# A change to a kernel

A Trainium2 kernel in raw Bass. Each change is traced through the code before it is run; then its result is given, and at the end why.

## The inputs

From the reference program:

~~~python
D_MODEL = 2048
BATCH = 1
SEQ = 256
DEPTH = 1
HEAD_DIM = 128
N_ATT_HEADS = 8
N_KV_GROUPS = 2
HEADS_PER_GROUP = N_ATT_HEADS // N_KV_GROUPS
ATT_WIDTH = N_ATT_HEADS * HEAD_DIM
KV_WIDTH = N_KV_GROUPS * HEAD_DIM
N_CONV_GROUPS = 8
CONV_WIDTH = N_CONV_GROUPS * HEAD_DIM
MIX_WIDTH = ATT_WIDTH + CONV_WIDTH
N_MIX_GROUPS = N_ATT_HEADS + N_CONV_GROUPS
N_BRANCH = 3
CMP_BLOCK = 32
CMP_STRIDE = 16
CMP_HIDDEN = 512
SLC_BLOCK = 64
N_SELECT = 16
WINDOW = 512
Q_BLOCK = 128
CONV_K = 3
PEER_HEADS = 8
N_KEYS = 128
N_EXPERTS = N_KEYS * N_KEYS
PEER_QDIM = 256
PEER_HALF = PEER_QDIM // 2
PEER_TOPK = 16
TOKEN_CHUNK = 128
ALPHA = (2.0 * DEPTH) ** 0.25
BETA = (8.0 * DEPTH) ** -0.25
LN_EPS = 1e-5
RMS_EPS = 1e-6
NEG_INF = -1e30
FORCE_BONUS = 1e4
SPLIT_SIZES = (ATT_WIDTH, KV_WIDTH, KV_WIDTH, KV_WIDTH, KV_WIDTH, KV_WIDTH, KV_WIDTH,
               N_ATT_HEADS * N_BRANCH, CONV_WIDTH, CONV_WIDTH, CONV_WIDTH)
IN_WIDTH = sum(SPLIT_SIZES)
def setup_inputs(seed: int = 0) -> dict:
    key = jax.random.key(seed)
    ks = jax.random.split(key, 24)
    L, D = DEPTH, D_MODEL
    nrm = lambda k, shape, sc: jax.random.normal(k, shape, jnp.float32) * sc
    col_scale = np.concatenate([
        np.ones(ATT_WIDTH), np.ones(KV_WIDTH), np.full(KV_WIDTH, BETA), np.ones(KV_WIDTH),
        np.full(KV_WIDTH, BETA), np.ones(KV_WIDTH), np.full(KV_WIDTH, BETA),
        np.ones(N_ATT_HEADS * N_BRANCH), np.full(CONV_WIDTH, BETA), np.ones(CONV_WIDTH),
        np.ones(CONV_WIDTH)]).astype(np.float32)
    return {
        'x': nrm(ks[0], (BATCH, SEQ, D), 1.0),
        'w_in': nrm(ks[1], (L, D, IN_WIDTH), D ** -0.5) * jnp.asarray(col_scale),
        'cmp_k_pos': nrm(ks[2], (L, CMP_BLOCK, HEAD_DIM), 0.1),
        'cmp_k_w1': nrm(ks[3], (L, CMP_BLOCK * HEAD_DIM, CMP_HIDDEN), (CMP_BLOCK * HEAD_DIM) ** -0.5),
        'cmp_k_b1': nrm(ks[4], (L, CMP_HIDDEN), 0.01),
        'cmp_k_w2': nrm(ks[5], (L, CMP_HIDDEN, HEAD_DIM), CMP_HIDDEN ** -0.5),
        'cmp_v_pos': nrm(ks[6], (L, CMP_BLOCK, HEAD_DIM), 0.1),
        'cmp_v_w1': nrm(ks[7], (L, CMP_BLOCK * HEAD_DIM, CMP_HIDDEN), (CMP_BLOCK * HEAD_DIM) ** -0.5),
        'cmp_v_b1': nrm(ks[8], (L, CMP_HIDDEN), 0.01),
        'cmp_v_w2': nrm(ks[9], (L, CMP_HIDDEN, HEAD_DIM), CMP_HIDDEN ** -0.5),
        'conv_w': nrm(ks[10], (L, CONV_K, CONV_WIDTH), 0.5),
        'head_norm_g': 1.0 + nrm(ks[11], (L, MIX_WIDTH), 0.02),
        'w_out': nrm(ks[12], (L, MIX_WIDTH, D), BETA * MIX_WIDTH ** -0.5),
        'ln1_g': 1.0 + nrm(ks[13], (L, D), 0.02),
        'ln1_b': nrm(ks[14], (L, D), 0.01),
        'w_query': nrm(ks[15], (L, D, PEER_HEADS * PEER_QDIM), D ** -0.5),
        'sub_keys': nrm(ks[16], (L, PEER_HEADS, 2, N_KEYS, PEER_HALF), PEER_HALF ** -0.5),
        'expert_u': nrm(ks[17], (L, N_EXPERTS, D), D ** -0.5),
        'expert_v': nrm(ks[18], (L, N_EXPERTS, D), BETA),
        'ln2_g': 1.0 + nrm(ks[19], (L, D), 0.02),
        'ln2_b': nrm(ks[20], (L, D), 0.01),
    }
def setup_inputs(seed=0):
    import zlib
    import numpy as np
    out = dict(_drawn_inputs(seed))
    spreads = {}
    factors = {'cmp_k_pos': 3.051, 'cmp_k_b1': 31.207, 'cmp_v_b1': 2.96, 'ln2_g': 8.508, 'ln2_b': 16.746}
    for name, (base, spread) in spreads.items():
        noise = np.random.default_rng([zlib.crc32(name.encode()), seed]).standard_normal(out[name].shape)
        drawn = base * np.exp(spread * noise) if base else spread * noise
        out[name] = __import__('jax').numpy.asarray(drawn.astype(out[name].dtype))
    for name, factor in factors.items():
        out[name] = (out[name] * factor).astype(out[name].dtype)
    return out
~~~

## The kernel

This version passes the check below. Parts that the changes do not touch are left out, as marked.

~~~python
import concourse.bass as bass
from concourse import mybir
F32 = mybir.dt.float32
F32R = mybir.dt.float32r
BF16 = mybir.dt.bfloat16
U32 = mybir.dt.uint32
ALU = mybir.AluOpType
ACT = mybir.ActivationFunctionType
AX = mybir.AxisListType
P = 128
D = 2048
SEQ = 256
KC = D // P
# ... lines 14 to 21 left out
B0 = U0 + CONV_W
C0 = B0 + CONV_W
NCMP = (SEQ - 32) // 16 + 1
# ... lines 25 to 33 stand in the diff
RMS_EPS = 1e-6
MASKED = 1e30
SLOPES = [2.0 ** (-8.0 * (h + 1) / NH) for h in range(NH)]
S_KV = 0
S_CMP = S_KV + 16
S_GRP = S_CMP + 64
# ... lines 40 to 60 stand in the diff
        n = 2 if dt is BF16 else 4
        for s in shape[1:]:
            n *= s
        if offset is None:
            offset, top[0] = top[0], top[0] + (n + 31) // 32 * 32
        assert offset + n <= nc.sbuf_usable_end, name
        return nc.alloc_sbuf_tensor_at(name, shape, dt, offset=offset)
    K = 1024
    o_act = top[0]
    act_hi = at("act_hi", [P, KC, SEQ], F32R)
    act_lo = at("act_lo", [P, KC, SEQ], F32R)
# ... lines 72 to 83 stand in the diff
    pos = [oc + 64 * K]
    def tmp(name, shape, dt=F32):
        n = 4
# ... lines 87 to 90 left out
        assert pos[0] <= oc + 112 * K, name
# ... lines 92 to 151 left out
    qp = at("qp", [P, 2, 2, SEQ], F32, oc + 48 * K)
    scores = at("scores", [P, 16, 2, NKEY], F32, oc + 112 * K)
    rpos = [oc + 104 * K]
    def rtmp(name, shape, dt=F32):
        n = 4
        for s in shape[1:]:
            n *= s
        t = at(name, shape, dt, rpos[0])
# ... lines 160 to 166 stand in the diff
    t_idf = rtmp("t_idf", [P, 2, TOPK])
    cand = rtmp("cand", [P, 16, 16])
    cand2 = rtmp("cand2", [P, 16, 16])
# ... lines 170 to 218 stand in the diff
            n *= s
        names_ = "abc"[:len(shape)]
        if len(shape) == 1:
            return bank[i][:, 0:n]
        return bank[i][:, 0:n].rearrange("p (%s) -> p %s" % (" ".join(names_), " ".join(names_)),
                                         **dict(zip(names_, shape)))
# ... lines 225 to 227 left out
    def _(sp):
        def load_w(c, src, after):
            if after is not None:
                sp.wait_ge(S["lo_done"], after)
# ... lines 232 to 234 left out
        def load_x(q):
            sp.dma_start(xh[:, :, 512 * q:512 * q + 512], x_v[:, :, 512 * q:512 * q + 512]).then_inc(s_x[q], 16)
# ... lines 237 to 242 left out
        with sp.Fori(0, NG) as g:
            for t in range(10):
                for hh in range(2):
                    c = 2 * t + hh
                    after = S_GRP + GRP_SLOTS * g + 4 * (c - 3) if c >= 4 else 4 + 4 * c + (S_GRP + GRP_SLOTS - 16) * g
                    if t < 2:
                        sp.wait_ge(S["lo_done"], after)
                        for b in range(2):
                            src = kv_v[t, bass.ds(g, 1), b].rearrange("g p k c -> p k (g c)")
                            sp.dma_start(w_ring[:, c % 4, :, 128 * b:128 * b + 128],
                                         src[:, 8 * hh:8 * hh + 8, :]).then_inc(s_w[c % 4], 16)
                        continue
                    col = (0, 256, C0, U0, B0, C0 + 256, U0 + 256, B0 + 256)[t - 2] + 512 * g
                    load_w(c, win_v[:, 8 * hh:8 * hh + 8, bass.ds(col, 256)], after)
        for s0, view in ((S_OUT, wout_v), (S_Q, wq_v)):
            with sp.Fori(0, 4) as j:
                for c in range(4):
# ... lines 260 to 296 stand in the diff
        nc.gpsimd.memset(ident[:, :], 0.0)
        pool.drain()
        nc.gpsimd.affine_select(out=ident[:, :], in_=ident[:, :], compare_op=ALU.not_equal, fill=1.0,
                                base=0, pattern=[[-1, P]], channel_multiplier=1).then_inc(S["s_ident"], 1)
# ... lines 301 to 305 left out
        nc.gpsimd.memset(scc[:, :, :], 0.0)
        nc.gpsimd.memset(validc[:, :, :], 1.0)
        nc.gpsimd.memset(kc_all[:, :, :], 0.0)
# ... lines 309 to 315 stand in the diff
        pool.drain()
        nc.gpsimd.tensor_scalar(distc[:, :, :], distc[:, :, :], -15.5, None, ALU.add)
        nc.gpsimd.affine_select(out=dist1[:, :], in_=dist1[:, :], compare_op=ALU.is_ge, fill=MASKED,
                                base=128, pattern=[[-1, 256]], channel_multiplier=1)
        nc.gpsimd.affine_select(out=dist0[:, :], in_=dist0[:, :], compare_op=ALU.is_ge, fill=MASKED,
                                base=0, pattern=[[-1, 128]], channel_multiplier=1)
        pool.drain()
        nc.gpsimd.affine_select(out=distc[:, :, :], in_=distc[:, :, :], compare_op=ALU.is_ge, fill=MASKED,
                                base=-31, pattern=[[128, 2], [-16, 16]], channel_multiplier=1)
        nc.gpsimd.affine_select(out=validc[:, :, :], in_=validc[:, :, :], compare_op=ALU.is_ge, fill=0.0,
                                base=-31, pattern=[[128, 2], [-16, 16]], channel_multiplier=1)
        pool.drain()
        pool.nop().then_inc(S["s_const"], 1)
        for i in range(16):
            if i < 4:
                pool.wait_ge(s_w[i], 32)
            else:
                pool.wait_ge(S["lo_done"], S_CMP + 4 * (i - 3))
            pool.dma_start(w1_ring[:, i % 4, :, :], w1_v[i // 8][:, 4 * (i % 8):4 * (i % 8) + 4, :]
                           ).then_inc(s_w1[i % 4], 16)
        pool.wait_ge(S["lo_done"], S_CMP + 64)
        pool.dma_start(ln_g[:, :], ln1_g.partition_broadcast(P).rearrange("p a d -> p (a d)")).then_inc(S["s_lnrow"], 16)
# ... lines 338 to 367 stand in the diff
            for c in range(lo, hi):
                pe.wait_ge(S["lo_done"], s + c + 1)
                r = c % 4
                for kk in range(2):
                    k = 2 * c + kk
                    for b in range(2):
                        o = bank[acc][:, 256 * b:256 * b + 256]
                        half = slice(128 * b, 128 * b + 128)
# ... lines 376 to 387 left out
                ins.then_inc(S["slot_used"], 1)
# ... lines 389 to 493 left out
            tile("V", 1, s + 8)
# ... lines 495 to 543 left out
        for n in range(4):
            for i in range(4):
                ins = nc.tensor.transpose(bank[4 + n][:, 128 * i:128 * i + 128], skeys[:, 4 * n + i, :], ident[:, :])
            ins.then_inc(S["sk_mm"], 1)
        def scores_of(h, b):
            pe.wait_ge(S["acc_act"], 6 * NG + h + 1)
            for t in range(2):
                for c in range(2):
                    ins = nc.tensor.matmul(bank[2 + b][:, 256 * t + 128 * c:256 * t + 128 * c + 128],
# ... lines 553 to 555 left out
            ins.then_inc(S["score_mm"], 1)
        def odd_tile(j):
            tile("T", 1, S_Q + 16 * j + 8, 0, 4)
            pe.wait_ge(S["sk_ok"], 4)
            scores_of(2 * j, 0)
            tile("T", 1, S_Q + 16 * j + 8, 4, 8)
        odd_tile(0)
        with pe.Fori(1, 4) as j:
            pe.wait_ge(S["acc_act"], 6 * NG + 2 * j - 1)
            tile("T", 0, S_Q + 16 * j, 0, 2)
# ... lines 566 to 662 stand in the diff
            (prow[0:24, :], conv_w[0].rearrange("j (b c) -> (j b) c", c=P)),
            (prow[24:40, :], head_norm_g[0].rearrange("(b c) -> b c", c=P)),
# ... lines 665 to 670 left out
        for dst, src in small:
            act.dma_start(dst, src).then_inc(S["s_small"], 16)
        for kv in range(2):
            act.dma_start(w2[:, kv, :, :], (cmp_k_w2, cmp_v_w2)[kv][0].rearrange("(m p) d -> p m d", p=P)
                           ).then_inc(S["s_cw2"], 16)
        def hi_w(s, c, n):
            for q in range(c, c + n):
                if q % 4 == 0:
                    act.wait_ge(s_w[(q // 4) % 4], s_count(s, q))
                if not (isinstance(s, int) and s + q < 4):
                    act.wait_ge(S["slot_used"], s + q - 3)
                src = w_ring[:, (q // 4) % 4, 2 * (q % 4):2 * (q % 4) + 2, :].rearrange("p k c -> p (k c)")
                nc.scalar.activation(w_hi[:, q % 4, :], src, ACT.Copy).then_inc(S["hi_done"], 1)
# ... lines 684 to 829 left out
        def sub_keys_out():
            for n in range(4):
                act.wait_ge(S["sk_mm"], n + 1)
                nc.scalar.activation(skT[:, 4 * n:4 * n + 4, :].rearrange("p a n -> p (a n)"), bank[4 + n][:, :],
                                     ACT.Copy).then_inc(S["sk_ok"], 1)
# ... lines 835 to 845 left out
        def q_body(j, last):
            hi_w(S_Q + 16 * j, 4, 2)
            score_out(2 * j - 1, 1)
            hi_w(S_Q + 16 * j, 6, 2)
            q_rest(j, last)
# ... lines 851 to 922 stand in the diff
        def lo_w(s, c, n):
            for q in range(c, c + n):
                dve.wait_ge(S["hi_done"], s + q + 1)
                src = w_ring[:, (q // 4) % 4, 2 * (q % 4):2 * (q % 4) + 2, :].rearrange("p k c -> p (k c)")
                V.tensor_tensor(w_lo[:, q % 4, :], src, w_hi[:, q % 4, :].bitcast(F32), ALU.subtract
                                ).then_inc(S["lo_done"], 1)
        def transpose_lo(n0, u):
            dve.wait_ge(S["tr_hi"], n0 + u + 1)
            V.tensor_tensor(act_lo[:, 2 * u:2 * u + 2, :], bview(4 + u % 4, 2, SEQ),
                            act_hi[:, 2 * u:2 * u + 2, :].bitcast(F32), ALU.subtract).then_inc(S["tr_lo"], 1)
# ... lines 933 to 1122 left out
        def mean_rstd(st, mv, rs_, done_var, done_std):
            dve.drain()
            for t in range(2):
                V.bn_aggr(mv[:, t, :], st[:, t, :, :])
            dve.drain().then_inc(done_var, 1)
            dve.wait_ge(done_std, 1)
            V.reciprocal(rs_[:, :], rs_[:, :])
            dve.drain()
        def norm_cols(buf, mv, rs_, g_row, b_row, q, ready, tiles=(0, 1)):
            cols = slice(512 * q, 512 * q + 512)
            for t in tiles:
                V.scalar_tensor_tensor(buf[:, t, cols], buf[:, t, cols], mv[:, t, 0:1], g_row[:, cols],
                                       ALU.subtract, ALU.mult)
            dve.drain()
            for t in tiles:
                ins = V.scalar_tensor_tensor(buf[:, t, cols], buf[:, t, cols], rs_[:, t:t + 1], b_row[:, cols],
                                             ALU.mult, ALU.add)
            ins.then_inc(ready, 1)
        mean_rstd(lnst, lnmv, lnrs, S["var_ok"], S["std_ok"])
        dve.wait_ge(S["s_lnrow"], 32)
        norm_cols(xh, lnmv, lnrs, ln_g, ln_b, 0, S["ln1_done"])
        norm_cols(xh, lnmv, lnrs, ln_g, ln_b, 1, S["ln1_done"])
        for u in range(8):
            transpose_lo(8, u)
            if u >= 4:
                lo_w(S_Q, u, 1)
            if u in (1, 3):
                norm_cols(xh, lnmv, lnrs, ln_g, ln_b, 2 + u // 2, S["ln1_done"])
        lo_w(S_Q, 8, 12)
# ... lines 1152 to 1347 stand in the diff
        'expert_v', 'ln2_g', 'ln2_b']
def kernel(**inputs):
# ... lines 1350 to 1363 left out
~~~

## The check

Each version is built for the chip and then run in the instruction-level simulator with its race detector on. The run must end, and the outputs must be finite and agree with the reference within bounds. A version can fail by a data race, a semaphore race, a deadlock, NaN or inf, wrong values, a read of memory that it has not written, or a refusal by the build. The simulator fills memory that was never written with NaN and refuses most reads of bytes that still belong to an earlier tile.

## Change 1, to the kernel above

~~~diff
--- before.py
+++ after.py
@@ -25,9 +25,10 @@
 CHID = 512
 NKEY = 128
 TOPK = 16
+NU = 16
+RU = 8
+RV = 8
 PH = 8
-ET = 128
-HALF = ET // 2
 ALPHA = 2.0 ** 0.25
 SCALE = HD ** -0.5
 LN_EPS = 1e-5
@@ -40,21 +41,15 @@
 GRP_SLOTS = 80
 S_OUT = S_GRP + NG * GRP_SLOTS
 S_Q = S_OUT + 64
-S_U = S_Q + 64
-S_V = S_U + 4 * ET
 def build(nc, x, w_in, cmp_k_pos, cmp_k_w1, cmp_k_b1, cmp_k_w2, cmp_v_pos, cmp_v_w1, cmp_v_b1, cmp_v_w2,
           conv_w, head_norm_g, w_out, ln1_g, ln1_b, w_query, sub_keys, expert_u, expert_v, ln2_g, ln2_b, out):
-    h_spill = nc.dram_tensor("h_spill", (SEQ, D), F32).ap()
     x_v = x[0].rearrange("(t p) d -> p t d", p=P)
     out_v = out[0].rearrange("(t p) d -> p t d", p=P)
-    h_v = h_spill.rearrange("(t p) d -> p t d", p=P)
     win_v = w_in[0].rearrange("(k p) c -> p k c", p=P)
     kv_v = w_in[0][:, KV0 + 512:GATE0].rearrange("(k p) (b v g c) -> v g b p k c", p=P, b=2, v=2, g=NG)
     wout_v = w_out[0].rearrange("(k p) c -> p k c", p=P)
     wq_v = w_query[0].rearrange("(k p) c -> p k c", p=P)
     w1_v = [w[0].rearrange("(j p) c -> p j c", p=P) for w in (cmp_k_w1, cmp_v_w1)]
-    eu_v = expert_u[0].rearrange("(t p) d -> t p d", p=P)
-    ev_v = expert_v[0].rearrange("(q e p) (c d) -> q c p e d", e=2, p=P, c=2)
     base = (nc.sbuf_base + 63) // 64 * 64
     top = [base]
     def at(name, shape, dt, offset=None):
@@ -72,12 +67,9 @@
     w_hi = at("w_hi", [P, 4, 512], F32R)
     w_lo = at("w_lo", [P, 4, 512], F32R)
     o_ring = top[0]
-    u_ring = at("u_ring", [P, 2, D], F32)
-    v_ring = at("v_ring", [P, 2, 2, 1024], F32, o_ring)
     w_ring = at("w_ring", [P, 4, 8, 256], F32, o_ring)
-    coef = at("coef", [P, ET, SEQ], F32)
     oc = o_ring + 16 * K
-    end_coef = oc + 128 * K
+    top[0] = oc + 128 * K
     xh = at("xh", [P, 2, D], F32, oc + 16 * K)
     mix_hi = at("mix_hi", [P, KC, SEQ], F32R, oc + 32 * K)
     mix_lo = at("mix_lo", [P, KC, SEQ], F32R, oc + 48 * K)
@@ -160,7 +152,6 @@
         rpos[0] += (n + 31) // 32 * 32
         assert rpos[0] <= oc + 112 * K, name
         return t
-    rs = rtmp("rs", [P, 2, NKEY])
     rs2 = rtmp("rs2", [P, 2, NKEY])
     t_val = rtmp("t_val", [P, 2, TOPK])
     t_idx = rtmp("t_idx", [P, 2, TOPK], U32)
@@ -170,49 +161,47 @@
     b_idx = rtmp("b_idx", [P, TOPK], U32)
     b_ij = rtmp("b_ij", [P, 2, TOPK], U32)
     b_ijf = rtmp("b_ijf", [P, 2, TOPK])
-    b_val = rtmp("b_val", [P, TOPK])
     eq = rtmp("eq", [P, 2, TOPK, 16])
     b_id = rtmp("b_id", [P, 2, TOPK])
-    iota16 = rtmp("iota16", [P, 16])
-    g_rest = rtmp("g_rest", [P, SEQ])
-    picks = at("picks", [P, 3, 16, TOPK], F32, oc + 96 * K)
-    picks_t = at("picks_t", [P, 3, 2, PH, TOPK], F32, oc + 99 * K)
-    psum_k = at("psum_k", [P, 16], F32, oc + 102 * K)
-    res = at("res", [P, 2, D], F32, o_act)
-    c_hi = at("c_hi", [P, 4, SEQ], F32R, o_act + 16 * K)
-    c_lo = at("c_lo", [P, 4, SEQ], F32R, o_act + 20 * K)
-    l2st = at("l2st", [P, 2, 4, 6], F32, o_act + 24 * K)
-    l2mv = at("l2mv", [P, 2, 2], F32, o_act + 25 * K)
-    l2rs = at("l2rs", [P, 2], F32, o_act + 25 * K + 64)
-    l2shift = at("l2shift", [P, 1], F32, o_act + 25 * K + 96)
-    eps2 = at("eps2", [P, 2], F32, o_act + 25 * K + 128)
-    ln2g_sb = at("ln2g_sb", [P, D], F32, oc)
-    ln2b_sb = at("ln2b_sb", [P, D], F32, oc + 8 * K)
+    eid = at("eid", [P, NU, TOPK], U32, oc + 96 * K)
+    b_val = at("b_val", [P, NU, TOPK], F32, oc + 97 * K)
+    g_exp = at("g_exp", [P, NU, TOPK], F32, oc + 98 * K)
+    u_dot = at("u_dot", [P, NU, TOPK], F32, oc + 99 * K)
+    u_act = at("u_act", [P, NU, TOPK], F32, oc + 100 * K)
+    gate = at("gate", [P, NU, TOPK], F32, oc + 101 * K)
+    n_max = at("n_max", [P, NU], F32, oc + 102 * K)
+    g_sum = at("g_sum", [P, NU], F32, oc + 102 * K + 64)
+    g_inv = at("g_inv", [P, NU], F32, oc + 102 * K + 128)
+    l2st = at("l2st", [P, 2, 4, 6], F32, oc + 102 * K + 192)
+    l2mv = at("l2mv", [P, 2, 2], F32, oc + 102 * K + 384)
+    l2rs = at("l2rs", [P, 2], F32, oc + 102 * K + 416)
+    eps2 = at("eps2", [P, 1], F32, oc + 102 * K + 448)
+    u_slot = [at(f"u_slot{i}", [P, D], F32, (oc + 64 * K if i < 4 else o_act - 32 * K) + 8 * K * i) for i in range(RU)]
+    v_slot = [at(f"v_slot{i}", [P, D], F32, o_act + 32 * K + 8 * K * i if i < 6 else oc + 32 * K + 8 * K * (i - 6))
+              for i in range(RV)]
+    diag = at("diag", [P, 2, TOPK, P], F32, oc + 48 * K)
+    ln2g_sb = at("ln2g_sb", [P, D], F32, oc + 112 * K)
+    ln2b_sb = at("ln2b_sb", [P, D], F32, oc + 120 * K)
     ident = at("ident", [P, P], F32)
-    iota = at("iota", [P, P], F32)
-    iota_h = at("iota_h", [P, P], BF16)
-    tok_id = at("tok_id", [P, 2, SEQ], BF16)
-    tok_g = at("tok_g", [P, 3, SEQ], BF16)
-    oneB = at("oneB", [P, 2, 4, NKEY], BF16)
-    oneA = at("oneA", [P, 2, 4, HALF], BF16)
-    hotA = at("hotA", [P, 2, 3, 4, HALF], BF16)
-    bank = [nc.alloc_psum_tensor(f"bank{i}", [P, 512], F32) for i in range(8)]
-    names = """s_ident s_const s_small s_cw2 s_skeys s_lnrow s_ln2row s_hspill s_res s_out
+    iota16 = at("iota16", [P, 16], F32)
+    psum_all = nc.alloc_psum_tensor("psum_all", [P, 8, 512], F32)
+    bank = [psum_all[:, i, :] for i in range(8)]
+    h_bank = psum_all[:, 0:4, :].rearrange("p q c -> p (q c)")
+    names = """s_ident s_const s_small s_cw2 s_skeys s_lnrow s_ln2row s_out
         tr_done tr_hi tr_lo params_T params_ok gw_hi_ok gw_ready gate_mm gate_sig gate_ok
         blk_raw blk_hi_ok blk_ready hid_mm hid_ready hidT_mm hidT_ok cmp_mm cmp_ok
         hi_done lo_done slot_used acc_act acc_dve grp_ready
         qk_done biased exps probs_ready pt_done pt_act pt_dve o_done y_att
         squared y_conv norm_mm rms_ok mixf_ready mix_hi_ok mix_ready
         var_ok std_ok ln1_done sk_mm sk_ok score_mm score_ok
-        u_tr gelu_done picks_raw picks_exp picks_ok tok_mm tok_ok
-        equal_ready hot_ready hot_used g_mul c_hi_ok c_lo_ok pass_read eps2_ok var2_ok std2_ok shift2_ok scaled2
-        final_ok final_pool""".split()
+        ids_ok exp_ok h_copied dots_done gelu_ok coef_ok diag_ok v_used acc_taken eps2_ok var2_ok std2_ok
+        final_ok""".split()
     S = {n: nc.alloc_semaphore(n) for n in names}
     s_w = [nc.alloc_semaphore(f"s_w{i}") for i in range(4)]
     s_x = [nc.alloc_semaphore(f"s_x{i}") for i in range(4)]
     s_w1 = [nc.alloc_semaphore(f"s_w1_{i}") for i in range(4)]
-    s_u = [nc.alloc_semaphore(f"s_u{i}") for i in range(2)]
-    s_v = [nc.alloc_semaphore(f"s_v{i}") for i in range(2)]
+    s_u = [nc.alloc_semaphore(f"s_u{i}") for i in range(RU)]
+    s_v = [nc.alloc_semaphore(f"s_v{i}") for i in range(RV)]
     def bview(i, *shape):
         n = 1
         for s in shape:
@@ -260,37 +249,15 @@
                     t, hh = divmod(c, 2)
                     load_w(c, view[:, 8 * hh:8 * hh + 8, bass.ds(512 * j + 256 * t, 256)],
                            s0 + 16 * j + 4 * (c - 3))
-        def load_u(t, r):
-            sp.dma_start(u_ring[:, r, :], eu_v[bass.ds(t, 1)].rearrange("t p d -> p (t d)")).then_inc(s_u[r], 16)
-        for r in range(2):
-            sp.wait_ge(S["lo_done"], S_U - 8 + 4 * r)
-            load_u(r, r)
-        with sp.Fori(1, ET // 2) as j:
-            for r in range(2):
-                sp.wait_ge(S["u_tr"], 8 * j + 4 * r - 4)
-                load_u(2 * j + r, r)
-        def load_v(ps, i, r):
-            sp.dma_start(v_ring[:, r, :, :],
-                         ev_v[bass.ds(32 * (ps // 2) + 2 * i + r, 1), ps % 2].rearrange("q p e d -> p (q e) d")
-                         ).then_inc(s_v[r], 16)
-        for r in range(2):
-            sp.wait_ge(S["u_tr"], 4 * ET - 4 + 4 * r)
-            load_v(0, 0, r)
-        sp.wait_ge(S["slot_used"], S_V)
-        sp.dma_start(res[:, :, :], h_v).then_inc(S["s_res"], 16)
-        for ps in range(4):
-            with sp.Fori(1 if ps == 0 else 0, 16) as i:
-                for r in range(2):
-                    sp.wait_ge(S["lo_done"], S_V + 128 * ps + 8 * i + 4 * r - 4)
-                    load_v(ps, i, r)
-        def store(t, q, sem, count):
-            sp.wait_ge(sem, count)
-            sp.dma_start(out_v[:, t, 512 * q:512 * q + 512], res[:, t, 512 * q:512 * q + 512]).then_inc(S["s_out"], 16)
-        for q in range(3):
-            store(0, q, S["final_ok"], q + 1)
-            store(1, q, S["final_pool"], q + 1)
-        store(0, 3, S["final_ok"], 4)
-        store(1, 3, S["final_ok"], 5)
+        sp.wait_ge(S["ids_ok"], NU)
+        for row, src in ((ln2g_sb, ln2_g), (ln2b_sb, ln2_b)):
+            sp.dma_start(row[:, :], src.partition_broadcast(P).rearrange("p a d -> p (a d)")
+                         ).then_inc(S["s_ln2row"], 16)
+        for t in range(2):
+            for q in range(4):
+                sp.wait_ge(S["final_ok"], 4 * t + q + 1)
+                sp.dma_start(out_v[:, t, 512 * q:512 * q + 512], xh[:, t, 512 * q:512 * q + 512]
+                             ).then_inc(S["s_out"], 16)
         sp.wait_ge(S["s_out"], 16 * 8)
     @block.gpsimd
     def _(pool):
@@ -309,7 +276,7 @@
         for h in range(NH):
             nc.gpsimd.memset(nslope[:, h:h + 1], -SLOPES[h])
         kw = dict(allow_small_or_imprecise_dtypes=True)
-        nc.gpsimd.iota(iota[:, :], [[1, P]], base=0, channel_multiplier=0, **kw)
+        nc.gpsimd.iota(iota16[:, :], [[1, 16]], base=0, channel_multiplier=0, **kw)
         nc.gpsimd.iota(dist1[:, :], [[-1, 256]], base=128, channel_multiplier=1, **kw)
         nc.gpsimd.iota(dist0[:, :], [[-1, 128]], base=0, channel_multiplier=1, **kw)
         nc.gpsimd.iota(distc[:, :, :], [[128, 2], [-16, 16]], base=0, channel_multiplier=1, **kw)
@@ -338,30 +305,29 @@
         pool.dma_start(ln_b[:, :], ln1_b.partition_broadcast(P).rearrange("p a d -> p (a d)")).then_inc(S["s_lnrow"], 16)
         pool.wait_ge(S["slot_used"], S_Q)
         pool.dma_start(skeys[:, :, :], sub_keys[0].rearrange("h c n d -> n (h c) d")).then_inc(S["s_skeys"], 16)
-        pool.wait_ge(S["ln1_done"], 4)
-        pool.dma_start(h_v, xh[:, :, :]).then_inc(S["s_hspill"], 16)
-        pool.wait_ge(S["s_hspill"], 16)
-        def weigh(half, n, b):
-            pool.wait_ge(S["equal_ready"], n + 1)
-            gate = tok_g[:, :, bass.ds(4 * n - 256 * half, 4)].unsqueeze(3).to_broadcast([P, 3, 4, HALF])
-            nc.gpsimd.tensor_tensor(hotA[:, b, :, :, :], oneA[:, b, :, :].unsqueeze(1).to_broadcast([P, 3, 4, HALF]),
-                                    gate, ALU.mult).then_inc(S["hot_ready"], 1)
-        for half in range(2):
-            with pool.Fori(0, 32) as j:
-                for b in range(2):
-                    weigh(half, 64 * half + 2 * j + b, b)
-        pool.wait_ge(S["slot_used"], S_V + 2 * 128)
-        for row, src in ((ln2g_sb, ln2_g), (ln2b_sb, ln2_b)):
-            pool.dma_start(row[:, :], src.partition_broadcast(P).rearrange("p a d -> p (a d)")
-                           ).then_inc(S["s_ln2row"], 16)
-        pool.wait_ge(S["s_ln2row"], 32)
-        for q in range(3):
-            cols = slice(512 * q, 512 * q + 512)
-            pool.wait_ge(S["scaled2"], q + 1)
-            nc.gpsimd.tensor_tensor(res[:, 1, cols], res[:, 1, cols], ln2g_sb[:, cols], ALU.mult)
-            pool.drain()
-            nc.gpsimd.tensor_tensor(res[:, 1, cols], res[:, 1, cols], ln2b_sb[:, cols], ALU.add
-                                    ).then_inc(S["final_pool"], 1)
+        def gather_u(n, k):
+            m = TOPK * n + k
+            if k == 0:
+                pool.wait_ge(S["ids_ok"], n + 1)
+            if m >= RU:
+                pool.wait_ge(S["dots_done"], m - RU + 1)
+            nc.gpsimd.indirect_dma_start(out=u_slot[m % RU][:, :], out_offset=None, in_=expert_u[0],
+                                         in_offset=bass.IndirectOffsetOnAxis(ap=eid[:, n, k:k + 1], axis=0)
+                                         ).then_inc(s_u[m % RU], 16)
+        def gather_v(n, k):
+            m = TOPK * n + k
+            if m >= RV:
+                pool.wait_ge(S["v_used"], m - RV + 1)
+            nc.gpsimd.indirect_dma_start(out=v_slot[m % RV][:, :], out_offset=None, in_=expert_v[0],
+                                         in_offset=bass.IndirectOffsetOnAxis(ap=eid[:, n, k:k + 1], axis=0)
+                                         ).then_inc(s_v[m % RV], 16)
+        for k in range(TOPK):
+            gather_u(0, k)
+        for n in range(NU):
+            for k in range(TOPK):
+                if n + 1 < NU:
+                    gather_u(n + 1, k)
+                gather_v(n, k)
     @block.tensor
     def _(pe):
         def tile(kind, acc, s, lo=0, hi=8):
@@ -566,97 +532,20 @@
             scores_of(2 * j - 1, 1)
             tile("T", 0, S_Q + 16 * j, 2, 8)
             odd_tile(j)
-        def transpose_u(count, k, slot):
-            if k == 0:
-                pe.wait_ge(s_u[slot], count)
-            for i in range(4):
-                col = 512 * k + 128 * i
-                ins = nc.tensor.transpose(bank[4 + k][:, 128 * i:128 * i + 128],
-                                          u_ring[:, slot, col:col + 128], ident[:, :])
-            ins.then_inc(S["u_tr"], 1)
-        def gate_tokens(n, b, q0, q1):
-            if q0 == 0:
-                if not (isinstance(n, int) and n < 2):
-                    pe.wait_ge(S["g_mul"], n - 1)
-                pe.wait_ge(S["hot_ready"], n + 1)
-            for q in range(q0, q1):
-                for part in range(3):
-                    ins = nc.tensor.matmul(bank[2 + b][:, HALF * q:HALF * q + HALF], oneB[:, b, q, :],
-                                           hotA[:, b, part, q, :], start=(part == 0), stop=(part == 2))
-            if q1 == 4:
-                ins.then_inc(S["hot_used"], 1)
-        def transpose_picks():
-            pe.wait_ge(S["picks_ok"], 1)
-            for n in range(6):
-                a, t = divmod(n, 2)
-                ins = nc.tensor.transpose(bank[2 + n // 4][:, 128 * (n % 4):128 * (n % 4) + 128],
-                                          picks_t[:, a, t, :, :].rearrange("p h k -> p (h k)"), ident[:, :])
-            ins.then_inc(S["tok_mm"], 1)
-        def u_body(i, gated, last):
-            for c in range(16):
-                tt, k = divmod(c, 4)
-                if not (last and c >= 13):
-                    at_, ak = divmod(c + 3, 4)
-                    transpose_u(16 * (2 * i + at_ // 2 + 1), ak, at_ % 2)
-                pe.wait_ge(S["lo_done"], S_U + 16 * i + c + 1)
-                if k == 0 and not (isinstance(i, int) and 4 * i + tt < 2):
-                    pe.wait_ge(S["gelu_done"], 4 * i + tt - 1)
-                for n in range(4):
-                    dk = 4 * k + n
-                    o = bank[tt % 2][:, 0:SEQ]
-                    wh, wl = w_hi[:, k, 128 * n:128 * n + 128], w_lo[:, k, 128 * n:128 * n + 128]
-                    nc.tensor.matmul(o, wh, act_hi[:, dk, :], start=(dk == 0), stop=False)
-                    nc.tensor.matmul(o, wh, act_lo[:, dk, :], start=False, stop=False)
-                    ins = nc.tensor.matmul(o, wl, act_hi[:, dk, :], start=False, stop=(dk == KC - 1))
-                ins.then_inc(S["slot_used"], 1)
-                if isinstance(i, int) and i == 16 and c < 5:
-                    if c == 1:
-                        transpose_picks()
-                    if c == 4:
-                        pe.wait_ge(S["tok_ok"], 1)
-                        gate_tokens(0, 0, 0, 4)
-                if gated and c % 4 < 2 and not (isinstance(i, int) and i == 16 and c < 4):
-                    gate_tokens(4 * i - 64 + c // 4, (c // 4) % 2, 2 * (c % 4), 2 * (c % 4) + 2)
-        for k in range(3):
-            transpose_u(16, k, 0)
         scores_of(7, 1)
-        pe.wait_ge(S["score_ok"], 8)
-        u_body(0, False, False)
-        with pe.Fori(1, 16) as i:
-            u_body(i, False, False)
-        u_body(16, True, False)
-        with pe.Fori(17, 31) as i:
-            u_body(i, True, False)
-        u_body(31, True, True)
-        def v_body(ps, i, first, last):
-            b0 = (4, 4, 0, 4)[ps]
-            for c in range(8):
-                tt, jc = divmod(c, 2)
-                r = c % 4
-                pe.wait_ge(S["lo_done"], S_V + 128 * ps + 8 * i + c + 1)
-                if jc == 0:
-                    pe.wait_ge(S["c_lo_ok"], 64 * ps + 4 * i + tt + 1)
-                if first and ps in (1, 3) and tt == 0:
-                    pe.wait_ge(S["pass_read"], ps + jc)
-                for t in range(2):
-                    o = bank[b0 + 2 * t + jc][:, :]
-                    tk = slice(128 * t, 128 * t + 128)
-                    nc.tensor.matmul(o, c_hi[:, tt, tk], w_hi[:, r, :], start=first and tt == 0, stop=False)
-                    nc.tensor.matmul(o, c_hi[:, tt, tk], w_lo[:, r, :], start=False, stop=False)
-                    ins = nc.tensor.matmul(o, c_lo[:, tt, tk], w_hi[:, r, :], start=False,
-                                           stop=last and tt == 3)
-                ins.then_inc(S["slot_used"], 1)
-                if ps < 2 and c in (0, 1, 3, 4):
-                    b = c // 3
-                    q0 = 2 * (c % 3)
-                    gate_tokens(64 + 32 * ps + 2 * i + b, b, q0, q0 + 2)
-        for ps in range(4):
-            if ps == 2:
-                pe.wait_ge(S["g_mul"], 128)
-            v_body(ps, 0, True, False)
-            with pe.Fori(1, 15) as i:
-                v_body(ps, i, False, False)
-            v_body(ps, 15, False, True)
+        for n in range(NU):
+            for k in range(TOPK):
+                m = TOPK * n + k
+                if k == 0:
+                    pe.wait_ge(S["diag_ok"], n + 1)
+                if m == TOPK * PH:
+                    pe.wait_ge(S["acc_taken"], 1)
+                pe.wait_ge(s_v[m % RV], 16 * (m // RV + 1))
+                for q in range(4):
+                    ins = nc.tensor.matmul(bank[4 + q][:, :], diag[:, n % 2, k, :],
+                                           v_slot[m % RV][:, 512 * q:512 * q + 512],
+                                           start=m % (TOPK * PH) == 0, stop=m % (TOPK * PH) == TOPK * PH - 1)
+                ins.then_inc(S["v_used"], 1)
     @block.scalar
     def _(act):
         small = [
@@ -851,72 +740,44 @@
         with act.Fori(1, 3) as j:
             q_body(j, False)
         q_body(3, True)
-        def hi_u(i, c):
-            act.wait_ge(S["u_tr"], 16 * i + c + 1)
-            act.wait_ge(S["slot_used"], S_U + 16 * i + c - 3)
-            nc.scalar.activation(w_hi[:, c % 4, :], bank[4 + c % 4][:, :], ACT.Copy).then_inc(S["hi_done"], 1)
-        def gelu(i, tt):
-            act.wait_ge(S["slot_used"], S_U + 16 * i + 4 * tt + 4)
-            nc.scalar.activation(coef[:, bass.ds(4 * i + tt, 1), :].rearrange("p a t -> p (a t)"),
-                                 bank[tt % 2][:, 0:SEQ], ACT.Gelu_apprx_tanh).then_inc(S["gelu_done"], 1)
-        def u_body(i, last):
-            for tt in range(4):
-                for c in range(4 * tt + 3, 4 * tt + 7):
-                    if not (last and c >= 16):
-                        hi_u(i, c)
-                if not (last and tt == 3):
-                    gelu(i, tt)
-        act.wait_ge(S["s_hspill"], 16)
-        for c in range(3):
-            hi_u(0, c)
         score_out(7, 1)
-        with act.Fori(0, 16) as i:
-            u_body(i, False)
-        act.wait_ge(S["picks_raw"], 1)
-        nc.scalar.activation(picks[:, 2, :, :], picks[:, 2, :, :], ACT.Exp).then_inc(S["picks_exp"], 1)
-        with act.Fori(16, 31) as i:
-            u_body(i, False)
-        u_body(31, True)
-        def hi_v(ps, i, c):
-            if c % 4 == 0:
-                act.wait_ge(s_v[c // 4], 16 * (16 * ps + i + 1))
-            act.wait_ge(S["slot_used"], S_V + 128 * ps + 8 * i + c - 3)
-            tt, jc = divmod(c, 2)
-            nc.scalar.activation(w_hi[:, c % 4, :], v_ring[:, tt // 2, tt % 2, 512 * jc:512 * jc + 512],
-                                 ACT.Copy).then_inc(S["hi_done"], 1)
-        def hi_c(ps, i, tt):
-            m = 64 * ps + 4 * i + tt
-            if not (isinstance(m, int) and m < 4):
-                act.wait_ge(S["slot_used"], S_V + 2 * m - 6)
-            nc.scalar.activation(c_hi[:, tt, :],
-                                 coef[:, bass.ds(64 * (ps // 2) + 4 * i + tt, 1), :].rearrange("p a t -> p (a t)"),
-                                 ACT.Copy).then_inc(S["c_hi_ok"], 1)
-        def v_body(ps, i):
-            for tt in range(4):
-                first = tt == 0 and isinstance(i, int)
-                if not first:
-                    hi_c(ps, i, tt)
-                for jc in range(2):
-                    hi_v(ps, i, 2 * tt + jc)
-                if first:
-                    act.wait_ge(S["g_mul"], 64 * (ps // 2 + 1))
-                    hi_c(ps, i, tt)
-                if first and ps == 0:
-                    gelu(31, 3)
-        for ps in range(4):
-            v_body(ps, 0)
-            with act.Fori(1, 16) as i:
-                v_body(ps, i)
+        def copy_h(t):
+            for q in range(4):
+                ins = nc.scalar.activation(bank[q][:, :], xh[:, t, 512 * q:512 * q + 512], ACT.Copy)
+            ins.then_inc(S["h_copied"], 1)
+        def expo_gate(n):
+            act.wait_ge(S["ids_ok"], n + 1)
+            nc.scalar.activation(g_exp[:, n, :], b_val[:, n, :], ACT.Exp, bias=n_max[:, n:n + 1],
+                                 accum_out=g_sum[:, n:n + 1]).then_inc(S["exp_ok"], 1)
+        def gelu_unit(n):
+            act.wait_ge(S["dots_done"], TOPK * (n + 1))
+            nc.scalar.activation(u_act[:, n, :], u_dot[:, n, :], ACT.Gelu_apprx_tanh).then_inc(S["gelu_ok"], 1)
+        def diagonals(n):
+            act.wait_ge(S["coef_ok"], n + 1)
+            if n >= 2:
+                act.wait_ge(S["v_used"], TOPK * (n - 1))
+            for k in range(TOPK):
+                ins = nc.scalar.activation(diag[:, n % 2, k, :], ident[:, :], ACT.Copy, scale=gate[:, n, k:k + 1])
+            ins.then_inc(S["diag_ok"], 1)
+        def root(t):
+            act.wait_ge(S["var2_ok"], t + 1)
+            nc.scalar.activation(l2rs[:, t:t + 1], l2mv[:, t, 1:2], ACT.Sqrt, bias=eps2[:, 0:1]
+                                 ).then_inc(S["std2_ok"], 1)
+        act.wait_ge(S["score_ok"], 8)
+        copy_h(0)
+        expo_gate(0)
         act.wait_ge(S["eps2_ok"], 1)
-        nc.scalar.activation(l2rs[:, :], eps2[:, :], ACT.Sqrt)
-        act.drain()
-        act.wait_ge(S["var2_ok"], 1)
-        nc.scalar.activation(l2rs[:, :], l2mv[:, :, 1], ACT.Sqrt, bias=eps2[:, 0:1]).then_inc(S["std2_ok"], 1)
-        act.wait_ge(S["shift2_ok"], 1)
-        for q in range(3):
-            cols = slice(512 * q, 512 * q + 512)
-            nc.scalar.activation(res[:, 1, cols], res[:, 1, cols], ACT.Identity, scale=l2rs[:, 1:2],
-                                 bias=l2shift[:, 0:1]).then_inc(S["scaled2"], 1)
+        for n in range(NU):
+            if n + 1 < NU:
+                expo_gate(n + 1)
+            if n == PH - 1:
+                act.wait_ge(S["dots_done"], TOPK * PH)
+                copy_h(1)
+            gelu_unit(n)
+            diagonals(n)
+            if n == PH + 1:
+                root(0)
+        root(1)
     @block.vector
     def _(dve):
         V = nc.vector
@@ -1152,196 +1013,103 @@
         with dve.Fori(1, 3) as j:
             lo_w(S_Q + 16 * j, 4, 16)
         lo_w(S_Q + 48, 4, 12)
-        def lo_u(i, c, n):
-            for q in range(c, c + n):
-                dve.wait_ge(S["hi_done"], S_U + 16 * i + q + 1)
-                V.tensor_tensor(w_lo[:, q % 4, :], bank[4 + q % 4][:, :], w_hi[:, q % 4, :].bitcast(F32),
-                                ALU.subtract).then_inc(S["lo_done"], 1)
-        def top16(val, idx, src, other):
-            V.max(val[:, 0:8], src)
-            dve.drain()
-            V.max_index(idx[:, 0:8], val[:, 0:8], src)
-            V.match_replace(other, val[:, 0:8], src, -3.0e38)
-            dve.drain()
-            V.max(val[:, 8:16], other)
-            dve.drain()
-            V.max_index(idx[:, 8:16], val[:, 8:16], other)
-        dve.wait_ge(S["score_ok"], 8)
-        V.tensor_copy(iota16[:, :], iota[:, 0:16])
-        with dve.Fori(0, 16) as i:
-            lo_u(i, 0, 2)
-            V.tensor_copy(rs[:, :, :], scores[:, bass.ds(i, 1), :, :].rearrange("p a c n -> p (a c) n"))
-            dve.drain()
-            lo_u(i, 2, 1)
-            top16(t_val[:, 0, :], t_idx[:, 0, :], rs[:, 0, :], rs2[:, 0, :])
-            lo_u(i, 3, 2)
-            top16(t_val[:, 1, :], t_idx[:, 1, :], rs[:, 1, :], rs2[:, 1, :])
-            lo_u(i, 5, 2)
-            dve.drain()
-            V.tensor_copy(t_idf[:, :, :], t_idx[:, :, :])
+        def ids(n):
+            t, h = divmod(n, PH)
+            src = scores[:, 2 * h + t, :, :]
+            for a in range(2):
+                V.max(t_val[:, a, 0:8], src[:, a, :])
+            dve.drain()
+            for a in range(2):
+                V.max_index(t_idx[:, a, 0:8], t_val[:, a, 0:8], src[:, a, :])
+                V.match_replace(rs2[:, a, :], t_val[:, a, 0:8], src[:, a, :], -3.0e38)
+            dve.drain()
+            for a in range(2):
+                V.max(t_val[:, a, 8:16], rs2[:, a, :])
+            dve.drain()
+            for a in range(2):
+                V.max_index(t_idx[:, a, 8:16], t_val[:, a, 8:16], rs2[:, a, :])
             V.tensor_tensor(cand[:, :, :], t_val[:, 0, :].unsqueeze(2).to_broadcast([P, 16, 16]),
                             t_val[:, 1, :].unsqueeze(1).to_broadcast([P, 16, 16]), ALU.add)
             dve.drain()
-            lo_u(i, 7, 2)
+            V.tensor_copy(t_idf[:, :, :], t_idx[:, :, :])
             flat, flat2 = (a[:, :, :].rearrange("p a b -> p (a b)") for a in (cand, cand2))
-            V.max(b_val[:, 0:8], flat)
-            dve.drain()
-            V.max_index(b_idx[:, 0:8], b_val[:, 0:8], flat)
-            V.match_replace(flat2, b_val[:, 0:8], flat, -3.0e38)
-            dve.drain()
-            lo_u(i, 9, 2)
-            V.max(b_val[:, 8:16], flat2)
-            dve.drain()
-            V.max_index(b_idx[:, 8:16], b_val[:, 8:16], flat2)
+            best = b_val[:, n, :]
+            V.max(best[:, 0:8], flat)
+            dve.drain()
+            V.max_index(b_idx[:, 0:8], best[:, 0:8], flat)
+            V.match_replace(flat2, best[:, 0:8], flat, -3.0e38)
+            V.tensor_scalar(n_max[:, n:n + 1], best[:, 0:1], -1.0, None, ALU.mult)
+            dve.drain()
+            V.max(best[:, 8:16], flat2)
+            dve.drain()
+            V.max_index(b_idx[:, 8:16], best[:, 8:16], flat2)
             dve.drain()
             V.tensor_single_scalar(b_ij[:, 0, :], b_idx[:, :], 4, ALU.logical_shift_right)
             V.tensor_single_scalar(b_ij[:, 1, :], b_idx[:, :], 15, ALU.bitwise_and)
             dve.drain()
             V.tensor_copy(b_ijf[:, :, :], b_ij[:, :, :])
             dve.drain()
-            lo_u(i, 11, 2)
-            for a in range(2):
-                V.tensor_tensor(eq[:, a, :, :], b_ijf[:, a, :].unsqueeze(2).to_broadcast([P, TOPK, 16]),
-                                iota16[:, :].unsqueeze(1).to_broadcast([P, TOPK, 16]), ALU.is_equal)
-            dve.drain()
-            lo_u(i, 13, 1)
+            V.tensor_tensor(eq[:, :, :, :].rearrange("p a k s -> p (a k) s"),
+                            b_ijf[:, :, :].rearrange("p a k -> p (a k)").unsqueeze(2).to_broadcast([P, 2 * TOPK, 16]),
+                            iota16[:, :].unsqueeze(1).to_broadcast([P, 2 * TOPK, 16]), ALU.is_equal)
+            dve.drain()
             for a in range(2):
                 V.tensor_tensor(eq[:, a, :, :], eq[:, a, :, :],
                                 t_idf[:, a, :].unsqueeze(1).to_broadcast([P, TOPK, 16]), ALU.mult)
             dve.drain()
-            lo_u(i, 14, 1)
             V.tensor_reduce(b_id[:, :, :], eq[:, :, :, :], AX.X, ALU.add)
             dve.drain()
-            for a in range(2):
-                V.tensor_copy(picks[:, a, bass.ds(i, 1), :].rearrange("p a k -> p (a k)"), b_id[:, a, :])
-            V.tensor_copy(picks[:, 2, bass.ds(i, 1), :].rearrange("p a k -> p (a k)"), b_val[:, :])
-            lo_u(i, 15, 1)
-        dve.drain()
-        lo_u(16, 0, 1)
-        V.tensor_copy(psum_k[:, :], picks[:, 2, :, 0])
-        dve.drain()
-        V.tensor_tensor(picks[:, 2, :, :], picks[:, 2, :, :], psum_k[:, :].unsqueeze(2).to_broadcast([P, 16, TOPK]),
-                        ALU.subtract).then_inc(S["picks_raw"], 1)
-        lo_u(16, 1, 1)
-        dve.wait_ge(S["picks_exp"], 1)
-        V.tensor_reduce(psum_k[:, :], picks[:, 2, :, :], AX.X, ALU.add)
-        dve.drain()
-        V.reciprocal(psum_k[:, :], psum_k[:, :])
-        dve.drain()
-        V.tensor_tensor(picks[:, 2, :, :], picks[:, 2, :, :], psum_k[:, :].unsqueeze(2).to_broadcast([P, 16, TOPK]),
-                        ALU.mult)
-        dve.drain()
-        for a in range(3):
-            V.tensor_copy(picks_t[:, a, :, :, :], picks[:, a, :, :].rearrange("p (h t) k -> p t h k", t=2))
-        dve.drain().then_inc(S["picks_ok"], 1)
-        lo_u(16, 2, 1)
-        dve.wait_ge(S["tok_mm"], 1)
-        V.tensor_copy(tok_id[:, :, :], bview(2, 2, SEQ))
-        V.tensor_copy(g_rest[:, :], bank[3][:, 0:SEQ]).then_inc(S["tok_ok"], 1)
-        V.tensor_copy(iota_h[:, :], iota[:, :])
-        lo_u(16, 3, 1)
-        for part in range(3):
-            dve.drain()
-            V.tensor_copy(tok_g[:, part, :], g_rest[:, :])
-            dve.drain()
-            if part < 2:
-                V.tensor_tensor(g_rest[:, :], g_rest[:, :], tok_g[:, part, :], ALU.subtract)
-        def equal(n, b, half):
-            if not (isinstance(n, int) and n < 2):
-                dve.wait_ge(S["hot_used"], n - 1)
-            tok = bass.ds(4 * n - 256 * half, 4)
-            V.tensor_tensor(oneB[:, b, :, :], iota_h[:, :].unsqueeze(1).to_broadcast([P, 4, NKEY]),
-                            tok_id[:, 1, tok].unsqueeze(2).to_broadcast([P, 4, NKEY]), ALU.is_equal)
-            V.tensor_tensor(oneA[:, b, :, :],
-                            iota_h[:, HALF * half:HALF * half + HALF].unsqueeze(1).to_broadcast([P, 4, HALF]),
-                            tok_id[:, 0, tok].unsqueeze(2).to_broadcast([P, 4, HALF]), ALU.is_equal
-                            ).then_inc(S["equal_ready"], 1)
-        def gate_mul(n, b, half):
-            dve.wait_ge(S["hot_used"], n + 1)
-            view = coef[:, HALF * half:HALF * half + HALF, bass.ds(4 * n - 256 * half, 4)].rearrange("p k t -> p t k")
-            V.tensor_tensor(view, view, bview(2 + b, 4, HALF), ALU.mult).then_inc(S["g_mul"], 1)
-        dve.wait_ge(S["gelu_done"], HALF)
-        def u_gated(i, done, last):
-            n = 4 * i - 64
-            for c in range(16):
-                if c >= done:
-                    lo_u(i, c, 1)
-                if c % 4 == 2 and not (last and c == 14):
-                    equal(n + c // 4 + 1, (c // 4 + 1) % 2, 0)
-                if c in (5, 9, 13):
-                    gate_mul(n + c // 4 - 1, (c // 4 - 1) % 2, 0)
-            gate_mul(n + 3, 1, 0)
-        equal(0, 0, 0)
-        u_gated(16, 4, False)
-        with dve.Fori(17, 31) as i:
-            u_gated(i, 0, False)
-        u_gated(31, 0, True)
-        def lo_c(ps, i, tt):
-            dve.wait_ge(S["c_hi_ok"], 64 * ps + 4 * i + tt + 1)
-            tile_c = coef[:, bass.ds(64 * (ps // 2) + 4 * i + tt, 1), :].rearrange("p a t -> p (a t)")
-            V.tensor_tensor(c_lo[:, tt, :], tile_c, c_hi[:, tt, :].bitcast(F32), ALU.subtract
-                            ).then_inc(S["c_lo_ok"], 1)
-        def add_pass(ps, jc):
-            dve.wait_ge(S["slot_used"], S_V + 128 * (ps + 1) - 1 + jc)
-            col = 1024 * (ps % 2) + 512 * jc
-            for t in range(2):
-                cols = res[:, t, col:col + 512]
-                acc = bank[(4, 4, 0, 4)[ps] + 2 * t + jc][:, :]
-                if ps < 2:
-                    ins = V.scalar_tensor_tensor(cols, cols, ALPHA, acc, ALU.mult, ALU.add)
-                else:
-                    ins = V.tensor_tensor(cols, cols, acc, ALU.add)
-            if ps < 3:
-                ins.then_inc(S["pass_read"], 1)
-        def stats(q):
-            for t in range(2):
-                V.bn_stats(l2st[:, t, q, :], res[:, t, 512 * q:512 * q + 512])
-        def v_body(ps, i):
-            n = 64 + 32 * ps + 2 * i
-            for c in range(8):
-                tt, jc = divmod(c, 2)
-                if jc == 0 and not (c == 0 and isinstance(i, int)):
-                    lo_c(ps, i, tt)
-                dve.wait_ge(S["hi_done"], S_V + 128 * ps + 8 * i + c + 1)
-                V.tensor_tensor(w_lo[:, c % 4, :], v_ring[:, tt // 2, tt % 2, 512 * jc:512 * jc + 512],
-                                w_hi[:, c % 4, :].bitcast(F32), ALU.subtract).then_inc(S["lo_done"], 1)
-                if c == 1 and isinstance(i, int):
-                    lo_c(ps, i, 0)
-                if isinstance(i, int) and i == 0 and ps == 1 and c == 1:
-                    dve.wait_ge(S["s_res"], 16)
-                    add_pass(0, 0)
-                    add_pass(0, 1)
-                if isinstance(i, int) and i == 0 and ps > 1 and c in (4, 6):
-                    add_pass(ps - 1, c // 2 - 2)
-                if isinstance(i, int) and i == 15 and ps == 3 and c in (1, 4):
-                    stats(c // 3)
-                if ps < 2 and c in (1, 5) and not (ps == 1 and isinstance(i, int) and i == 15 and c == 5):
-                    equal(n + c // 4 + 1, (c // 4 + 1) % 2, 1)
-                if ps == 0 and c == 4 and isinstance(i, int):
-                    dve.wait_ge(S["gelu_done"], ET)
-                if ps < 2 and c in (4, 7):
-                    gate_mul(n + c // 7, c // 7, 1)
-        equal(64, 0, 1)
-        v_body(0, 0)
-        with dve.Fori(1, 16) as i:
-            v_body(0, i)
-        for ps in range(1, 4):
-            v_body(ps, 0)
-            with dve.Fori(1, 15) as i:
-                v_body(ps, i)
-            v_body(ps, 15)
+            V.scalar_tensor_tensor(eid[:, n, :], b_id[:, 0, :], float(NKEY), b_id[:, 1, :], ALU.mult, ALU.add
+                                   ).then_inc(S["ids_ok"], 1)
+        def dot(n, k):
+            m = TOPK * n + k
+            dve.wait_ge(s_u[m % RU], 16 * (m // RU + 1))
+            V.scalar_tensor_tensor(u_slot[m % RU][:, :], u_slot[m % RU][:, :], 1.0, h_bank, ALU.mult, ALU.mult,
+                                   accum_out=u_dot[:, n, k:k + 1]).then_inc(S["dots_done"], 1)
+        def gates_of(n):
+            dve.wait_ge(S["exp_ok"], n + 1)
+            V.reciprocal(g_inv[:, n:n + 1], g_sum[:, n:n + 1])
+            dve.wait_ge(S["gelu_ok"], n + 1)
+            dve.drain()
+            V.scalar_tensor_tensor(gate[:, n, :], u_act[:, n, :], g_inv[:, n:n + 1], g_exp[:, n, :],
+                                   ALU.mult, ALU.mult).then_inc(S["coef_ok"], 1)
+        def take(t):
+            dve.wait_ge(S["v_used"], TOPK * PH * (t + 1))
+            for q in range(4):
+                cols = xh[:, t, 512 * q:512 * q + 512]
+                ins = V.scalar_tensor_tensor(cols, cols, ALPHA, bank[4 + q][:, :], ALU.mult, ALU.add)
+            ins.then_inc(S["acc_taken"], 1)
+            dve.drain()
+            for q in range(4):
+                V.bn_stats(l2st[:, t, q, :], xh[:, t, 512 * q:512 * q + 512])
+            dve.drain()
+            V.bn_aggr(l2mv[:, t, :], l2st[:, t, :, :])
+            dve.drain().then_inc(S["var2_ok"], 1)
+        def finish(t):
+            dve.wait_ge(S["std2_ok"], t + 1)
+            V.reciprocal(l2rs[:, t:t + 1], l2rs[:, t:t + 1])
+            dve.drain()
+            for q in range(4):
+                norm_cols(xh, l2mv, l2rs, ln2g_sb, ln2b_sb, q, S["final_ok"], (t,))
+        dve.wait_ge(S["score_ok"], 8)
+        ids(0)
         V.memset(eps2[:, :], LN_EPS).then_inc(S["eps2_ok"], 1)
-        for jc in range(2):
-            add_pass(3, jc)
-            dve.drain()
-            stats(2 + jc)
-        mean_rstd(l2st, l2mv, l2rs, S["var2_ok"], S["std2_ok"])
-        V.scalar_tensor_tensor(l2shift[:, :], l2mv[:, 1, 0:1], -1.0, l2rs[:, 1:2], ALU.mult, ALU.mult
-                               ).then_inc(S["shift2_ok"], 1)
+        for n in range(NU):
+            if n % PH == 0:
+                dve.wait_ge(S["h_copied"], n // PH + 1)
+            for k in range(TOPK):
+                dot(n, k)
+                if k == 0 and n:
+                    gates_of(n - 1)
+                if k == 1 and n + 1 < NU:
+                    ids(n + 1)
+                if k == 2 and n == PH + 1:
+                    take(0)
+        gates_of(NU - 1)
         dve.wait_ge(S["s_ln2row"], 32)
-        for q in range(4):
-            norm_cols(res, l2mv, l2rs, ln2g_sb, ln2b_sb, q, S["final_ok"], (0,))
-        norm_cols(res, l2mv, l2rs, ln2g_sb, ln2b_sb, 3, S["final_ok"], (1,))
+        finish(0)
+        take(1)
+        finish(1)
     block_cm.__exit__(None, None, None)
 _INS = ['x', 'w_in', 'cmp_k_pos', 'cmp_k_w1', 'cmp_k_b1', 'cmp_k_w2', 'cmp_v_pos', 'cmp_v_w1', 'cmp_v_b1',
         'cmp_v_w2', 'conv_w', 'head_norm_g', 'w_out', 'ln1_g', 'ln1_b', 'w_query', 'sub_keys', 'expert_u',
~~~

### Trace

**Step 1, hunks in order.**
- Constants: `ET`/`HALF` go; `NU = 16`, `RU = RV = 8` arrive.
- `S_U`, `S_V`, `h_spill`, `eu_v`, `ev_v` go.
- `u_ring`, `v_ring`, `coef` go; `top[0] = oc + 128 * K`.
- `rs` goes. `eid` to `eps2` are placed at oc+96K to 102K+452. New: eight `u_slot`, eight `v_slot`, `diag`. `ln2g_sb`/`ln2b_sb` move to oc+112K and oc+120K.
- PSUM becomes one `psum_all`, with `bank[i]` views and `h_bank` over banks 0-3. New semaphores, `s_u` and `s_v` eight each.
- SP: loads ln2 rows after `ids_ok` 16, stores from `xh`.
- Pool: `iota16` replaces `iota`; spill and `weigh` go; `gather_u`/`gather_v` arrive.
- PE: dense expert matmuls become diagonal matmuls into banks 4-7.
- ACT: `copy_h`, `expo_gate`, `gelu_unit`, `diagonals`, `root`.
- DVE: `ids`, `dot`, `gates_of`, `take`, `finish`.

**Step 2, addresses.** `act_hi` and `act_lo` are 16K each, `w_hi` and `w_lo` 8K each, so o_ring = o_act+48K and oc = o_act+64K. Formerly `u_ring` (16K) and `coef` (128K) advanced top to oc+128K; the assignment gives the same value. `u_slot` 0-3: oc+64K to 96K. `u_slot` 4-7: `o_act - 32K + 8K*i`, i.e. o_act to o_act+32K. `v_slot` 0-5: o_act+32K to o_act+80K = oc+16K, exactly where `xh` begins. `v_slot` 6-7: oc+32K to 48K. `diag`: 2·16·128·4 = 16K, oc+48K to 64K. `xh` keeps oc+16K to 32K. The state arrays are 1K each from 96K; 102K holds `n_max` 64, `g_sum` 64, `g_inv` 64, `l2st` 192 to +384, `l2mv` 16, `l2rs` 8 at +416, `eps2` at +448. `rtmp` starts at 104K and uses about 5.8K of 8K. No live pair overlaps.

**Step 3, are old tenants dead at the first write?** `gather_u(0, 0)` waits `ids_ok` 1. DVE raises it after `score_ok` 8, which follows `scores_of(7, 1)`, the last PE work on queries. The Trainium skill's tensor page says matmuls complete in program order, so `act_hi`, `act_lo`, `w_hi`, `w_lo` and `qp` have been read. Every v gather is issued later on the Pool queue, behind that wait. The ln2 rows overwrite `scores` only after `ids_ok` 16, attached to the last instruction of `ids(15)`, with drains after the score reads.

The old `hspill` wait on ACT came after `q_body(3, True)`, so the query-phase writers on ACT up to there were not held by it and could not safely have used these bytes. The query placements are partly left out, but that absence of a wait argues for `xh` intact. `copy_h(0)` follows `score_ok` 8, downstream of the transposes of all of `xh`.

**Step 5, `ids(n)`.** `t, h = divmod(n, 8)` and `scores[:, 2 * h + t]` match the old `(h t)` order. `t_val` is drained before `max_index`, `rs2` before the second `max`. `cand` reads `t_val[:, :, 8:16]` after a drain. `t_idf` copies `t_idx` after the drain following `cand`. `b_idx >> 4` selects a row of `cand`, `& 15` a column. `eq` as [P, 32, 16] agrees with `b_ijf` flattened to 32. `eid = b_id0 * 128 + b_id1`, at most 16383, exact in fp32 and in range for 16384 rows. The old tile/partition numbering was the same. `iota16` is written before `s_const`.

**Step 6, u ring.** m=0..7 need no slot wait; m=8 waits `dots_done` 1; m=255 waits 248. Each semaphore has one DMA in flight, since gather m follows dot m-8, which waited for `16 * ((m-8) // 8 + 1)`. The skill's DMA page asks for one semaphore per in-flight slot; this meets it. The v ring is alike: gather m waits `v_used` m-7, and matmul m waits `16 * (m // 8 + 1)`.

**Step 7, can the queues lock?** Pool iteration 0: `gather_u(1, 0)` waits `ids_ok` 2 (DVE after `dot(0, 1)`) and `dots_done` 9; both are reachable with unit 0 already gathered. `gather_u(1, 8)` waits `dots_done` 17, so `dot(1, 0)`, issued. `gates_of(0)` follows that dot; ACT needs `dots_done` 16 for `gelu_unit(0)`, then `coef_ok` 1 for `diagonals(0)`. `gather_v(0, 8)` waits `v_used` 1, which needs `diag_ok` 1 and `s_v[0]`, both available.
Middle, n=7: ACT takes `ids_ok` 9 (DVE n=7, k=1), then `dots_done` 128, then `copy_h(1)`. DVE waits `h_copied` 2 before `dot(8, 0)`. Pool, stopped at `dots_done` 129, is released by that dot.
At DVE n=9, k=2, `take(0)` waits `v_used` 128. Gather (7, 15) sits behind `dots_done` 136, long met, and `diag_ok` 8 came from `gates_of(7)` at n=8. PE at m=128 needs `acc_taken` 1, and nothing before `take(0)` needs `v_used` above 128: `diagonals(8)` needs 112.
Then ACT `diagonals(9)` needs `coef_ok` 10, from DVE n=10, past the take; `root(0)` follows. Last: `diagonals(15)` waits `v_used` 224; `finish(0)`, `take(1)` at 256, `root(1)`, `finish(1)`. No cycle appears.

**Step 8, PSUM.** DVE reads banks 0-3, PE writes 4-7. ACT rewrites 0-3 only after `dots_done` 128. DVE reads 4-7 in `take(0)` while PE is held by `acc_taken`. `start` is true at m=0 and 128 for each of four banks, `stop` at 127 and 255; one open group per bank. Outputs are 512 fp32, one bank. `dot` has one PSUM tensor and one SBUF tensor, within the limit of one PSUM tensor input; the advanced-details page allows a multi-bank read on trn2. Earlier bank 4-7 readers ended at `sk_ok` 4, which PE awaited.

**Step 9, operands and arithmetic.** Matmul gives sum over p of diag[p,i]·v[p,:], i.e. gate_i·v_i. `diag` half n%2 is rewritten after `v_used` 16(n-1), when unit n-2 is consumed. `gate` = gelu · 1/sum · exp, with `g_inv` drained before use as a scalar. The Exp bias is -max, drained and signalled. `dot` writes in place with equal input and output patterns, so no shifted overlap. Whether the builder accepts `accum_out` on `scalar_tensor_tensor`, with a sum, and uint32 offsets is not shown; the Trainium skill's vector page does describe accumulator outputs. Copy with a [P, 1] scale is ordinary ACT form.

**Step 10, tail.** `take` drains before `bn_stats`, before `bn_aggr`, and before `var2_ok`. ACT writes `l2rs` one column at a time. `norm_cols` raises `final_ok` four times per t, matching `4 * t + q + 1`; eight stores reach 128. The ln2 rows are waited at 32, the full count of both DMAs. `take(1)` writes `xh[:, 1]`, disjoint from the stores of t=0 in flight.

**Step 11, weighing.** No fault was found. Residual risk lies in builder acceptance of the accumulating DVE form and the indirect gather, and in unseen query-phase placements. The riskiest new access is the gather into `v_slot` and `u_slot` over `w_ring` and `act_hi`, closed by `pool.wait_ge(S["ids_ok"], n + 1)` behind `dve.wait_ge(S["score_ok"], 8)`. The forecast is a pass.

Verdict before the run: it passes the check (chance of passing: 82 in 100).

### Result

The version passed the check. It also gave the right result on a Trainium2 chip.

## Why change 1 passed

A near version was refused by the build:

~~~text
AssertionError: SBUF tensor l2rs_137 offset=186896 not aligned to 32
  line 1129, in kernel: build(nc, *args, out)
  line 177, in build: l2rs = at("l2rs", [P, 2], F32, oc + 102 * K + 400)
  line 62, in at: return nc.alloc_sbuf_tensor_at(name, shape, dt, offset=offset)
~~~

From that version to this one:

~~~diff
--- before.py
+++ after.py
@@ -175,6 +175,6 @@
     l2st = at("l2st", [P, 2, 4, 6], F32, oc + 102 * K + 192)
     l2mv = at("l2mv", [P, 2, 2], F32, oc + 102 * K + 384)
-    l2rs = at("l2rs", [P, 2], F32, oc + 102 * K + 400)
-    eps2 = at("eps2", [P, 1], F32, oc + 102 * K + 416)
+    l2rs = at("l2rs", [P, 2], F32, oc + 102 * K + 416)
+    eps2 = at("eps2", [P, 1], F32, oc + 102 * K + 448)
     u_slot = [at(f"u_slot{i}", [P, D], F32, (oc + 64 * K if i < 4 else o_act - 32 * K) + 8 * K * i) for i in range(RU)]
     v_slot = [at(f"v_slot{i}", [P, D], F32, o_act + 32 * K + 8 * K * i if i < 6 else oc + 32 * K + 8 * K * (i - 6))
@@ -195,5 +195,5 @@
         squared y_conv norm_mm rms_ok mixf_ready mix_hi_ok mix_ready
         var_ok std_ok ln1_done sk_mm sk_ok score_mm score_ok
-        ids_ok exp_ok h_copied dots_done gelu_ok gate_ok diag_ok v_used acc_taken eps2_ok var2_ok std2_ok
+        ids_ok exp_ok h_copied dots_done gelu_ok coef_ok diag_ok v_used acc_taken eps2_ok var2_ok std2_ok
         final_ok""".split()
     S = {n: nc.alloc_semaphore(n) for n in names}
@@ -754,5 +754,5 @@
             nc.scalar.activation(u_act[:, n, :], u_dot[:, n, :], ACT.Gelu_apprx_tanh).then_inc(S["gelu_ok"], 1)
         def diagonals(n):
-            act.wait_ge(S["gate_ok"], n + 1)
+            act.wait_ge(S["coef_ok"], n + 1)
             if n >= 2:
                 act.wait_ge(S["v_used"], TOPK * (n - 1))
@@ -1073,5 +1073,5 @@
             dve.drain()
             V.scalar_tensor_tensor(gate[:, n, :], u_act[:, n, :], g_inv[:, n:n + 1], g_exp[:, n, :],
-                                   ALU.mult, ALU.mult).then_inc(S["gate_ok"], 1)
+                                   ALU.mult, ALU.mult).then_inc(S["coef_ok"], 1)
         def take(t):
             dve.wait_ge(S["v_used"], TOPK * PH * (t + 1))
~~~

The build accepts this version because every printed fixed SBUF offset lands on a 32-byte multiple. The easiest place to break that was the packed tail after `g_inv`. The message gives the rule: `SBUF tensor l2rs_137 offset=186896 not aligned to 32`. From 186896 = oc + 104448 + 400, oc is 82048, or 2564 · 32. `l2mv` at +384 is 12 · 32 and ends at +400, so packing `l2rs` directly behind it gave 12.5 · 32. The line `l2rs = at("l2rs", [P, 2], F32, oc + 102 * K + 416)` uses 13 · 32, and `eps2` at +448 uses 14 · 32; the ranges stay disjoint.

The near version had a second difference that its run never reached. Its `names` string would hold `gate_ok` twice, since the attention part already has `gate_sig gate_ok`. In `S = {n: nc.alloc_semaphore(n) for n in names}` one key keeps one handle, unless the allocator refuses the repeated name. Not run. Here `coef_ok` occurs once, is raised by `gates_of`, and is awaited by `diagonals`.

At run time, the slots over `act_hi` and `w_ring` are safe behind `ids_ok`, after `score_ok` 8, and both rings reuse slots only after `dots_done` or `v_used`.

The trace in hindsight. The forecast was right. Steps 6 and 7 carry the run-time case: gather 8 waits `dots_done` 1, gather 255 waits 248, `diagonals(15)` waits `v_used` 224, and `take(0)` waits 128. Step 2 checked offsets only for overlap; it listed `l2rs` at +416 without checking 32-byte alignment, the rule the near version met. No step compared the new semaphore names with the old ones. Step 4 reasoned about left-out query placements from the absence of a wait, a guess. The result settles, for this code, Step 9's doubt about `accum_out` on `scalar_tensor_tensor` and the uint32 offsets: the build accepts them, and the separate chip run gave the right result.

To carry over. When a change packs small SBUF tensors at hand-written offsets, check each start for 32-byte alignment as well as overlap. When it adds names to a list that becomes dictionary keys, check that each name is new.
